# A change to a kernel

A Trainium2 kernel in raw Bass. Each change is traced through the code before it is run; then its result is given, and at the end why.

## The inputs

From the reference program:

~~~python
D_MODEL = 1024
BATCH = 1
SEQ = 512
DEPTH = 2
CHUNK = 64
Q_BLOCK = 128
N_MIXERS = 2
ATTN_HEADS = 8
ATTN_HEAD_DIM = 64
ATTN_WIDTH = ATTN_HEADS * 2 * ATTN_HEAD_DIM
ROPE_DIM = ATTN_HEAD_DIM // 4
ROPE_THETA = 500000.0
CONV_WIDTH = 3
CONV_CH = D_MODEL
D_FF = -(-8 * D_MODEL // (3 * 256)) * 256
ALPHA = (2 * DEPTH) ** 0.25
BETA = (8 * DEPTH) ** -0.25
N_ATTN_LAYERS = (DEPTH + 1) // 2
N_CONV_LAYERS = DEPTH // 2
LN_EPS = 1e-5
NEG_INF = -1e30
DEPTH_2 = 1
N_HEADS_ATTN = 8
N_KV_HEADS = 2
HEAD_DIM_ATTN = 64
ATTN_GROUP = N_HEADS_ATTN // N_KV_HEADS
WINDOW = 128
ATTN_BLOCK = WINDOW
N_REL_BUCKETS = 32
REL_MAX_DISTANCE = 128
N_HEADS_MLSTM = 4
HEAD_DIM_MLSTM = 128
MLSTM_CHUNK = 64
CONV_WIDTH_2 = 5
ATTN_Q_W = N_HEADS_ATTN * HEAD_DIM_ATTN
ATTN_KV_W = N_KV_HEADS * HEAD_DIM_ATTN
MLSTM_W = N_HEADS_MLSTM * HEAD_DIM_MLSTM
MLSTM_GATE_W = 2 * 2 * N_HEADS_MLSTM
MERGE_W = 2 * D_MODEL
D_IN_PROJ = sum(IN_SPLITS)
N_GROUPS = 4
EXPERTS_PER_GROUP = 8
TOP_K_EXPERT = 2
def setup_inputs(seed=0):
    out = dict(first_inputs(seed))
    for name, value in second_inputs(seed + 1).items():
        if name != "x":
            out[name + "_2"] = value
    return out
def setup_inputs(seed=0):
    import zlib
    import numpy as np
    out = dict(_drawn_inputs(seed))
    spreads = {}
    factors = {'attn_lambda_q2': 5.712,
     'attn_subln_g': 2.909,
     'norm1_g_2': 3.376,
     'attn_q_gain_2': 6.664,
     'attn_k_gain_2': 7.375,
     'attn_sink_2': 8.0,
     'mlstm_conv_b_2': 18.733,
     'mlstm_out_gain_2': 4.933,
     'merge_b_2': 7.072,
     'norm2_g_2': 2.704,
     'b_router_group_2': 3.343,
     'b_router_expert_2': 3.149}
    for name, (base, spread) in spreads.items():
        noise = np.random.default_rng([zlib.crc32(name.encode()), seed]).standard_normal(out[name].shape)
        drawn = base * np.exp(spread * noise) if base else spread * noise
        out[name] = __import__('jax').numpy.asarray(drawn.astype(out[name].dtype))
    for name, factor in factors.items():
        out[name] = (out[name] * factor).astype(out[name].dtype)
    return out
~~~

## The kernel

This version passes the check below. Parts that the changes do not touch are left out, as marked.

~~~python
import math
from contextlib import ExitStack, contextmanager
import numpy as np
import concourse.bass as bass
from concourse import mybir
F32 = mybir.dt.float32
F32R = mybir.dt.float32r
I32 = mybir.dt.int32
U32 = mybir.dt.uint32
ALU = mybir.AluOpType
ACT = mybir.ActivationFunctionType
AX_X = mybir.AxisListType.X
P = 128
SEQ = 512
TILES = SEQ // P
D = 1024
DC = D // P
BANKF = 512
# ... lines 19 to 45 left out
GROUPS2, EXPERTS, D_EXP = 4, 32, 512
EPG = EXPERTS // GROUPS2
TOP = 2
ROUTE = EXPERTS + GROUPS2
HALFB = P // 2
MORE = 16
UNITS = EXPERTS + MORE
PAIRS = UNITS // 2
SLOTS = 12
ROUND = 8388608.0
# ... lines 56 to 72 left out
class Count:
    def __init__(self, sem):
        self.sem, self.start, self.n, self.first = sem, 0, 0, 0
    def add(self, k=1):
        self.n += k
        return self.now
    @property
    def now(self):
        return self.start + self.n
    def mod(self, m):
        return (self.first + self.n) % m
@contextmanager
def turns(eng, n, per):
    if isinstance(n, int) and n < 1:
        return
    first = {c: c.now for c in per}
    with eng.Fori(0, n) as i:
        for c, k in per.items():
            c.start, c.n, c.first = i * k + first[c], 0, first[c]
# ... lines 92 to 94 left out
    for c, k in per.items():
        c.start, c.n, c.first = first[c] + n * k, 0, first[c] + n * k
# ... lines 97 to 103 left out
def build(nc, A, out):
    ctx = ExitStack()
    with ctx:
        base = (nc.sbuf_base + 63) // 64 * 64
        at = [base]
        def place(name, shape, dt, where=at):
            size = int(np.prod(shape[1:])) * 4
            t = nc.alloc_sbuf_tensor_at(name, shape, dt, offset=where[0])
            where[0] += (size + 31) // 32 * 32
            return t
        def sem(name):
            return ctx.enter_context(nc.semaphore(name))
# ... lines 116 to 118 left out
        xhi = place("xhi", [P, DC, SEQ], F32R)
        xlo = place("xlo", [P, DC, SEQ], F32R)
# ... lines 121 to 123 left out
        gb = place("gb", [P, 2, D], F32)
        ident = place("ident", [P, P], F32)
# ... lines 126 to 204 left out
        rwraw = place("rwraw", [P, DC, ROUTE], F32, ar)
        rwhi = place("rwhi", [P, DC, ROUTE], F32R, ar)
        rwlo = place("rwlo", [P, DC, ROUTE], F32R, ar)
        ae = [arena]
        wexp = [place(f"wexp{n}", [P, 4 * BANKF], F32, ae) for n in range(SLOTS - 1)]
        ar = ae
        rwraw = place("rwraw", [P, DC, ROUTE], F32, ar)
        rwhi = place("rwhi", [P, DC, ROUTE], F32R, ar)
        rwlo = place("rwlo", [P, DC, ROUTE], F32R, ar)
        assert ar[0] <= nc.sbuf_usable_end
        ae = [base]
        xg = place("xg", [P, D], F32, ae)
        mx = place("mx", [P, DC, P], F32, ae)
        gsil = place("gsil", [P, D_EXP], F32, ae)
        mh = place("mh", [P, D_EXP], F32, ae)
        mhT = place("mhT", [P, D_EXP // P, P], F32, ae)
        assert ae[0] <= base + RING * 2 * BANKF * 4
        ae = [base + RING * 2 * BANKF * 4]
        wexp.append(place(f"wexp{SLOTS - 1}", [P, 4 * BANKF], F32, ae))
        ybuf = place("ybuf", [P, D], F32, ae)
        el = place("el", [P, TILES, EXPERTS], F32, ae)
        em = place("em", [P, TILES, EXPERTS], F32, ae)
# ... lines 227 to 241 stand in the diff
        mark = place("mark", [P, 1], F32, ae)
        be = place("be", [P, UNITS + 4], I32, ae)
        befl = place("befl", [P, MORE, EXPERTS], F32, ae)
        bef = place("bef", [P, MORE + 4], F32, ae)
        assert ae[0] <= base + 3 * RING * 2 * BANKF * 4
# ... lines 247 to 254 stand in the diff
        relrows = nc.dram_tensor("relrows", [HEADS, P * NREL], F32, kind="Internal").ap()
        y2d = nc.dram_tensor("y2d", [TOP * SEQ, D], F32, kind="Internal").ap()
        x2d = nc.dram_tensor("x2d", [SEQ, D], F32, kind="Internal").ap()
        ps = ctx.enter_context(nc.psum_tensor("ps", [P, 8, BANKF], F32))
        w_loaded = [sem(f"w_loaded{s}") for s in range(RING)]
        w_hi = sem("w_hi")
        w_lo = sem("w_lo")
# ... lines 262 to 347 left out
        hm_gain = sem("hm_gain")
        ym_hi = sem("ym_hi")
        ym_lo = sem("ym_lo")
        u_sum = sem("u_sum")
        u_hi = sem("u_hi")
        u_lo = sem("u_lo")
        x2_stored = [sem(f"x2_stored{n}") for n in range(2)]
# ... lines 355 to 367 stand in the diff
        idx_now = sem("idx_now")
        xg_in = sem("xg_in")
        xg_turned = sem("xg_turned")
        mx_ready = sem("mx_ready")
        g_silu = sem("g_silu")
        h_ready = sem("h_ready")
# ... lines 374 to 384 left out
        cut = gb[:, 1, 0:2 * P].rearrange("p (d t) -> p d t", d=2)
        relkept = qkT[:, HEADS:2 * HEADS, :]
        otok = qk[:, :, :, :].rearrange("p a t n -> p (a t n)").rearrange("p (b d) -> p b d", d=D)
        wq = A["attn_w_qkv"][0].rearrange("(k p) n -> p k n", p=P)
        wo = A["attn_w_o"][0].rearrange("(k p) n -> p k n", p=P)
        block = ctx.enter_context(nc.Block())
        @block.sync
        def _(sp):
# ... lines 393 to 406 left out
            def moe_loads(sp):
                wx = A["l_expert"]
# ... lines 409 to 417 left out
                more = sp.value_load(be[0:1, UNITS:UNITS + 1], min_val=EXPERTS // 2 - 1, max_val=PAIRS - 1)
                def expert(n):
                    return sp.value_load(be[0:1, bass.ds(n, 1)], min_val=0, max_val=EXPERTS - 1)
# ... lines 421 to 423 left out
                for t in range(TILES):
                    for k in range(TOP):
# ... lines 426 to 449 left out
            def ffn_stream(layer):
                wg = A["ffn_w_gate"][layer].rearrange("(k p) n -> p k n", p=P)
                wu = A["ffn_w_up"][layer].rearrange("(k p) n -> p k n", p=P)
                wd = A["ffn_w_down"][layer].rearrange("(k p) n -> p k n", p=P)
# ... lines 454 to 458 left out
            wc = A["conv_w_in"][0].rearrange("(k p) (three n) -> p k three n", p=P, three=3)
            looped(DC, lambda g, u, s: [(wraw[:, s, :, part * P:(part + 1) * P], wc[:, 2 * u:2 * u + 2, part, bass.ds(g * P, P)])
                                        for part in range(3)])
            rows_stream(A["conv_w_out"][0].rearrange("(k p) n -> p k n", p=P), DC, DC, (1, 0))
            ffn_stream(1)
            w2 = A["w_in_2"][0].rearrange("(k p) n -> p k n", p=P)
# ... lines 465 to 479 left out
            wba = A["w_branch_attn_2"][0].rearrange("(k p) n -> p k n", p=P)
            wbm = A["w_branch_mlstm_2"][0].rearrange("(k p) n -> p k n", p=P)
# ... lines 482 to 484 left out
            rows_stream(A["w_out_2"][0].rearrange("(k p) n -> p k n", p=P), DC, RING, (0, 1))
# ... lines 486 to 488 left out
        def _(act):
            loads = [Count(w_loaded[s]) for s in range(RING)]
            hi, step = Count(w_hi), Count(act_step)
# ... lines 492 to 494 left out
            def split(cols=BANKF, dmas=1, behind=RING, dst=None):
                s = hi.mod(RING)
                act.wait_ge(w_loaded[s], loads[s].add(16 * dmas))
                if dst is None and hi.first + hi.n >= RING:
# ... lines 499 to 501 left out
            def xt_split(t):
                for b in range(2):
                    act.wait_ge(xt_full, xthi.now + 1)
                    act.copy(xhi[:, 4 * b:4 * b + 4, t * P:(t + 1) * P],
                             ps[:, 2 * t + b, :].rearrange("p (c n) -> p c n", c=4)).then_inc(xt_hi, 1)
                    xthi.add()
            def roots(t, kinds):
                for kind in kinds:
                    act.wait_ge(ms_ready, sd.now + 1)
                    act.activation(rstd[:, t:t + 1], mv[:, t, 1:2], ACT.Sqrt, bias=epsc[:, kind:kind + 1],
                                   scale=1.0 if kind == 0 else 1.0 / D).then_inc(sd_ready, 1)
# ... lines 513 to 524 left out
            act.dma_start(ident[:, :], A["c_ident"]).then_inc(const_in, 16)
            act.dma_start(hres[:, :, :], A["x"][0].rearrange("(t p) d -> p t d", p=P)).then_inc(x_in, 16)
            act.dma_start(cosx[:, :, :, :], A["c_cos"]).then_inc(const_in, 16)
            act.dma_start(sinx[:, :, :, :], A["c_sin"]).then_inc(const_in, 16)
            for n, name in enumerate(("q1", "k1", "q2", "k2")):
                act.dma_start(lamv[:, n, :], A[f"attn_lambda_{name}"][0].partition_broadcast(P)).then_inc(const_in, 16)
            act.dma_start(gsub[:, 0:1], A["attn_subln_g"][0].rearrange("(e a) -> e a", a=1)).then_inc(const_in, 16)
            act.dma_start(gb[:, 0, :], A["ln1_g"][0].partition_broadcast(P)).then_inc(gb_in, 16)
            act.dma_start(gb[:, 1, :], A["ln1_b"][0].partition_broadcast(P)).then_inc(gb_in, 16)
            act.dma_start(rows[0:BUCKETS + 1, 0, 0:HEADS], A["l_rel_table"]).then_inc(rel_in, 16)
            act.dma_start(rows[0:BUCKETS + 1, 1, :], A["c_buckets"]).then_inc(rel_in, 16)
# ... lines 536 to 551 left out
            for k in range(U1 + 4):
# ... lines 553 to 569 left out
                if k >= 4:
                    u = k - 4
                    b, h = divmod(u, HEADS)
# ... lines 573 to 581 left out
            for b in range(TILES):
                act.wait_ge(on_turned, b + 1)
                act.activation(xhi[:, :, b * P:(b + 1) * P].rearrange("p (b c) n -> p b c n", b=2),
                               ps[:, 2 * b:2 * b + 2, :].rearrange("p b (c n) -> p b c n", c=4),
                               ACT.Identity, scale=gsub[:, 1:2]).then_inc(oh_ready, 1)
# ... lines 587 to 590 left out
            def next_norm(g, b):
                act.dma_start(gb[:, 0, :], g.partition_broadcast(P)).then_inc(gb_in, 16)
                if b is not None:
                    act.dma_start(gb[:, 1, :], b.partition_broadcast(P)).then_inc(gb_in, 16)
# ... lines 595 to 610 left out
            def ffn(next_split, kinds=(0,)):
# ... lines 612 to 616 left out
                first = hi.now - RING
                for _ in range(FC - 3 * RING):
                    split()
                for i in range(RING):
                    act.wait_ge(w_used, first + 2 * (i + 1))
# ... lines 622 to 627 left out
            next_norm(A["ln2_g"][0], A["ln2_b"][0])
            ffn(lambda: split(cols=3 * P, dmas=3, behind=2 * RING))
            next_norm(A["ln1_g"][1], A["ln1_b"][1])
            for k in range(3):
                act.dma_start(cw[:, k, :], A["l_conv_w"][:, k, :]).then_inc(cw_in, 16)
# ... lines 633 to 641 left out
            next_norm(A["ln2_g"][1], A["ln2_b"][1])
            act.dma_start(g3[:, :], A["norm1_g_2"][0].partition_broadcast(P)).then_inc(g3_in, 16)
            ffn(lambda: split(behind=2 * RING), (0, 1))
            act.dma_start(gb[:, 0, :], A["norm2_g_2"][0].partition_broadcast(P)).then_inc(gb_in, 16)
            act.dma_start(gwraw[:, :, :], A["w_in_2"][0].rearrange("(k p) n -> p k n", p=P)[:, :, COL_GATE:COL_MG]).then_inc(gw_in, 16)
            act.dma_start(vecs[:, :], A["l_vecs"]).then_inc(vec_in, 16)
            act.dma_start(cut[:, :, :], A["c_cut"]).then_inc(vec_in, 16)
# ... lines 649 to 661 left out
            for d in range(2):
                f = slice(64 * d + 32, 64 * d + 36)
                act.wait_ge(gate_arg, d + 1)
                act.activation(rows[f, 1, :], rows[f, 1, :], ACT.Exp).then_inc(gate_exp, 1)
            for d in range(2):
                f = slice(64 * d + 32, 64 * d + 36)
# ... lines 668 to 671 left out
            first = used.now
            left = [4 * len(PARTS) - (RING - 1)]
            def side_kept(g):
                act.wait_ge(w_used, first + 4 * (g + 1))
# ... lines 676 to 682 left out
            def keep_probs(j):
                n, h = divmod(j, HEADS)
# ... lines 685 to 689 left out
            for k in range(U1 + 2):
# ... lines 691 to 694 left out
                if k < U1:
                    n, h = divmod(k, HEADS)
# ... lines 697 to 719 left out
            for u in range(2 * MH):
                h, d = divmod(u, 2)
# ... lines 722 to 725 left out
                for si in range(TILES):
# ... lines 727 to 731 left out
                    dia = slice(si * P, (si + 1) * P)
# ... lines 733 to 737 left out
            act.wait_ge(hm_gain, 1)
            act.copy(xhi[:, 4:8, :], scr4).then_inc(ym_hi, 1)
            for half in range(2):
                for _ in range(RING):
                    split()
                act.wait_ge(u_sum, half + 1)
                act.copy(uhi[:, 4 * half:4 * half + 4, :], mgs[:, 4 * half:4 * half + 4, :]).then_inc(u_hi, 1)
# ... lines 745 to 751 stand in the diff
                act.wait_ge(xn_ready, 32 + 2 * (t + 1))
                act.dma_start(x2d[t * P:(t + 1) * P, :], scr[:, t % 2, :]).then_inc(x2_stored[t % 2], 16)
            norm_tail(lambda: None, (1,), split_tile=split_and_store)
            act.wait_ge(e_arg, 1)
            act.activation(earg[:, :, :], earg[:, :, :], ACT.Exp).then_inc(e_exp, 1)
            act.wait_ge(routed, 1)
            more = act.value_load(be[0:1, UNITS:UNITS + 1], min_val=EXPERTS // 2 - 1, max_val=PAIRS - 1)
# ... lines 759 to 773 left out
        def _(pool):
# ... lines 775 to 815 left out
            pool.tensor_copy(xhi[:, 0:4, :], q2T[:, :, :]).then_inc(ya_hi, 1)
            pool.wait_ge(ya_hi, 1)
            pool.tensor_tensor(xlo[:, 0:4, :], q2T[:, :, :], xhi[:, 0:4, :].bitcast(F32), ALU.subtract).then_inc(ya_lo, 1)
# ... lines 819 to 821 left out
            pool.wait_ge(route_in, 48)
            pool.tensor_copy(rwhi[:, :, :], rwraw[:, :, :]).then_inc(pool_step, 1)
            pool.wait_ge(pool_step, 4)
            pool.tensor_tensor(rwlo[:, :, :], rwraw[:, :, :], rwhi[:, :, :].bitcast(F32), ALU.subtract).then_inc(rw_split, 1)
# ... lines 826 to 835 left out
            more = pool.value_load(be[0:1, UNITS:UNITS + 1], min_val=EXPERTS // 2 - 1, max_val=PAIRS - 1)
            last_token, last_row = pool.to_reg(SEQ - 1), pool.to_reg(TOP * SEQ - 1)
            steps = Count(idx_now)
            def column(m, n):
# ... lines 840 to 843 left out
                pool.tensor_tensor(mark[:, :], ident[:, 0:1], ident[:, 0:1], ALU.mult).then_inc(idx_now, 1)
# ... lines 845 to 864 left out
        def _(dve):
            step = Count(dve_step)
# ... lines 867 to 869 left out
            def run(ins, count=step):
                ins.then_inc(count.sem, 1)
                dve.wait_ge(count.sem, count.add())
            relk = Count(rel_kept)
            def xt_low(t):
                for b in range(2):
                    dve.wait_ge(xt_hi, xtlo.now + 1)
                    hiv, lov = (x[:, 4 * b:4 * b + 4, t * P:(t + 1) * P] for x in (xhi, xlo))
# ... lines 878 to 883 left out
            def ln_rest(t, last=None):
# ... lines 885 to 889 left out
                run(dve.scalar_tensor_tensor(h, h, mv[:, t, 0:1], gb[:, 0, :], ALU.subtract, ALU.mult))
                dve.wait_ge(sd_ready, ms.now)
                run(dve.reciprocal(rstd[:, t:t + 1], rstd[:, t:t + 1]))
                for a in range(2):
                    c = slice(a * BANKF, (a + 1) * BANKF)
                    run(dve.scalar_tensor_tensor(h[:, c], h[:, c], rstd[:, t:t + 1], gb[:, 1, c], ALU.mult, ALU.add), last or xn)
# ... lines 896 to 953 left out
            run(dve.tensor_reduce(lams[:, 0:2], lamv[:, 0::2, :], AX_X, ALU.add), lp)
# ... lines 955 to 960 left out
            def peak(u):
# ... lines 962 to 965 left out
                run(dve.tensor_reduce(nmax[:, u % 2, :], ps[:, bk:bk + 2, 0:nk], AX_X, ALU.max, negate=True), mx)
# ... lines 967 to 976 left out
            def keep_o(u):
                b, h = divmod(u, HEADS)
# ... lines 979 to 992 left out
            def scale_o(b):
                oh = otok[:, b, :].rearrange("p (h e) -> p h e", e=P)
                run(dve.tensor_tensor(oh, oh, orstd[:, b * HEADS:(b + 1) * HEADS].unsqueeze(2).to_broadcast([P, HEADS, P]), ALU.mult), onr)
            def o_low(b):
                dve.wait_ge(oh_ready, b + 1)
                hiv = xhi[:, :, b * P:(b + 1) * P].rearrange("p (b c) n -> p b c n", b=2)
                lov = xlo[:, :, b * P:(b + 1) * P].rearrange("p (b c) n -> p b c n", b=2)
# ... lines 1000 to 1034 left out
            per_step = {step: 4}
# ... lines 1036 to 1050 left out
            def rms_scale(t, gain):
# ... lines 1052 to 1054 left out
                for a in range(2):
                    c = slice(a * BANKF, (a + 1) * BANKF)
                    run(dve.scalar_tensor_tensor(x[:, c], h[:, c], rstd[:, t:t + 1], gain[:, c], ALU.mult, ALU.mult), xn)
            def both_norms(t):
                ln_rest(t, last=step)
# ... lines 1060 to 1068 left out
            def head_norm(v, s, n, cols):
                run(dve.tensor_tensor(s, v, v, ALU.mult))
                run(dve.tensor_reduce(ds2[:, 0:n], s, AX_X, ALU.add))
# ... lines 1072 to 1074 left out
                return ds2[:, 0:n].unsqueeze(2).to_broadcast([P, n, DH2])
# ... lines 1076 to 1099 left out
            for d in range(2):
                f = slice(64 * d + 32, 64 * d + 36)
# ... lines 1102 to 1110 left out
            def gate_scan(d):
                f, i = slice(64 * d + 32, 64 * d + 36), slice(64 * d, 64 * d + 4)
# ... lines 1113 to 1121 left out
            def conv(n):
                m, c = divmod(n, MH)
# ... lines 1124 to 1126 left out
                for k in range(1, TAPS):
                    run(dve.scalar_tensor_tensor(y, cpad[m][:, c, k:k + SEQ], tap(k), y, ALU.mult, ALU.add), cv if k == TAPS - 1 else step)
# ... lines 1129 to 1131 left out
            first = used.now
            mx2, pr2 = Count(c2_max), Count(c2_prob)
            dve.wait_ge(relb_in, 16 * HEADS)
            for k in range(U1):
                n, h = divmod(k, HEADS)
# ... lines 1137 to 1139 left out
                q = slice(k % 2, k % 2 + 1)
                if ENDED.get(k) == KM:
                    dve.wait_ge(w_used, first + 4)
                    for b in range(MH):
                        run(dve.tensor_copy(cpad[1][:, b, PADT:PADT + SEQ], ps[:, 4 + b, :]), bf)
                if ENDED.get(k) == VM:
                    dve.wait_ge(w_used, first + 8)
# ... lines 1147 to 1169 left out
            for u in range(2 * MH):
                h, d = divmod(u, 2)
                if d == 0:
                    dve.wait_ge(st_full, h + 1)
                for si in range(TILES):
# ... lines 1175 to 1182 left out
                    run(dve.scalar_tensor_tensor(scr4[:, si, t0:t1], ps[:, si, t0:t1], float(P) ** -0.5, wt[:, n % 2, t0:t1],
# ... lines 1184 to 1193 left out
                for t in range(TILES):
                    dst = hacc[:, t, h, :]
                    cnt = nk_ if t == TILES - 1 else step
# ... lines 1197 to 1203 left out
            run(dve.tensor_reduce(ds2[:, 0:16], s3, AX_X, ALU.add))
# ... lines 1205 to 1207 left out
            run(dve.tensor_tensor(hv, hv, ds2[:, 0:16].unsqueeze(2).to_broadcast([P, 16, P]), ALU.mult))
# ... lines 1209 to 1211 left out
            for h in range(MH):
                run(dve.tensor_scalar(scr4[:, h, :], ps[:, h, :], vecs[:, V_OG + h:V_OG + h + 1], None, ALU.mult),
                    hg if h == MH - 1 else step)
            dve.wait_ge(ym_hi, 1)
            run(dve.tensor_tensor(xlo[:, 4:8, :], scr4, xhi[:, 4:8, :].bitcast(F32), ALU.subtract), Count(ym_lo))
# ... lines 1217 to 1226 left out
            def add_half(t, a):
                c = slice(a * BANKF, (a + 1) * BANKF)
# ... lines 1229 to 1234 left out
                    run(dve.tensor_tensor_reduce(x, h, h, 1.0, 0.0, ALU.mult, ALU.add, mv[:, t, 0:1]))
                else:
                    run(dve.tensor_tensor_reduce(x, h, h, 1.0, mv[:, t, 0:1], ALU.mult, ALU.add, mv[:, t, 1:2]), ms)
            def add_rest(t):
                if t == 0:
                    dve.wait_ge(gb_in, gbs.add(16))
                rms_scale(t, gb[:, 0, :])
# ... lines 1242 to 1248 stand in the diff
            col = lambda v, n: v.unsqueeze(2).to_broadcast([P, TILES, n])
            R = lambda n: rs[:, n, 0, :]
            M1 = 1024.0
            def first_max(v, n, top, at, tmp, mask):
                run(dve.tensor_reduce(top, v, AX_X, ALU.max))
                run(dve.tensor_tensor(tmp, v, col(top, n), ALU.is_lt))
                run(dve.scalar_tensor_tensor(tmp, tmp, M1, tok4(iota[:, 0:n], n), ALU.mult, ALU.add))
                run(dve.tensor_reduce(at, tmp, AX_X, ALU.min))
                run(dve.tensor_tensor(mask, tok4(iota[:, 0:n], n), col(at, n), ALU.is_equal))
            first_max(gl[:, :, :], GROUPS2, R(0), R(1), g16[:, 0, :, :], g16[:, 1, :, :])
            run(dve.tensor_scalar(g16[:, 2, :, :], g16[:, 1, :, :], 1.0, HUGE, ALU.subtract, ALU.mult))
            wide = lambda v: v.rearrange("p t g -> p (t g)").unsqueeze(2).to_broadcast([P, TILES * GROUPS2, EPG])
            fold = lambda v: v.rearrange("p t (g e) -> p (t g) e", e=EPG)
            run(dve.tensor_tensor(fold(em[:, :, :]), fold(el[:, :, :]), wide(g16[:, 1, :, :]), ALU.mult))
            run(dve.tensor_tensor(fold(em[:, :, :]), fold(em[:, :, :]), wide(g16[:, 2, :, :]), ALU.add))
            first_max(em[:, :, :], EXPERTS, R(2), R(3), et[:, :, :], pick[:, 0, :, :])
# ... lines 1265 to 1270 stand in the diff
            run(dve.tensor_reduce(R(6), earg[:, 1:5, :].rearrange("p g t -> p t g"), AX_X, ALU.add))
            run(dve.tensor_scalar(R(7), earg[:, 0, :], 1.0, None, ALU.add))
            run(dve.tensor_tensor(R(6), R(6), R(7), ALU.mult))
# ... lines 1274 to 1296 stand in the diff
            run(dve.scalar_tensor_tensor(RR(14), RR(9), float(EXPERTS - 1), RR(10), ALU.add, ALU.add))
            run(dve.tensor_tensor(RR(14), RR(14), mine, ALU.subtract))
            run(dve.tensor_tensor(RR(14), RR(14), RR(13), ALU.mult))
            run(dve.tensor_tensor(RR(11), RR(14), mine, ALU.add))
            run(dve.tensor_scalar(RR(15), RR(11), 0.5, -0.25, ALU.mult, ALU.add))
            run(dve.tensor_scalar(RR(15), RR(15), ROUND, None, ALU.add))
# ... lines 1303 to 1308 stand in the diff
            run(dve.tensor_reduce(bef[one, 0:MORE], befl[one, :, :], AX_X, ALU.add))
            run(dve.tensor_copy(be[one, 0:EXPERTS], iota[one, 0:EXPERTS]))
            run(dve.tensor_scalar(be[one, EXPERTS:UNITS], bef[one, 0:MORE], float(EXPERTS - 1), None, ALU.min))
            half_up = bef[one, MORE:MORE + 1]
# ... lines 1313 to 1330 stand in the diff
            run(dve.tensor_copy(idx[:, :, 0:PAIRS], slots[:, :, :]), Count(routed))
            more = dve.value_load(be[0:1, UNITS:UNITS + 1], min_val=EXPERTS // 2 - 1, max_val=PAIRS - 1)
            def hidden(n):
                dve.wait_ge(g_silu, n + 1)
                dve.wait_ge(m_used, n * SLOTS + 8)
                if not isinstance(n, int) or n > 0:
                    dve.wait_ge(h_turned, n)
# ... lines 1338 to 1352 left out
            for t in range(TILES):
                dve.wait_ge(y_in[t], 32)
                for k in range(TOP):
                    run(dve.scalar_tensor_tensor(hres[:, t, :], wexp[2 * t + k][:, 0:D],
                                                 wk[:, k, t:t + 1], hres[:, t, :], ALU.mult, ALU.add), xn if k else step)
        @block.tensor
        def _(pe):
# ... lines 1360 to 1364 left out
            def three(dst, ahi, alo, bhi, blo, start, stop):
                pe.matmul(dst, ahi, bhi, start=start, stop=False)
                pe.matmul(dst, ahi, blo, start=False, stop=False)
                return pe.matmul(dst, alo, bhi, start=False, stop=stop)
            def turn(t, src):
                for c in range(DC):
                    mm = pe.transpose(ps[:, 2 * t + c // 4, (c % 4) * P:(c % 4 + 1) * P], src[:, c * P:(c + 1) * P], ident[:, :])
# ... lines 1372 to 1374 left out
            def turn_normed(t, source=None):
                src = source(t) if source else hres[:, t, :]
                for b in range(2):
                    pe.wait_ge(xn_ready, xnr.add())
                    for c in range(4 * b, 4 * b + 4):
                        mm = pe.transpose(ps[:, 2 * t + b, (c % 4) * P:(c % 4 + 1) * P], src[:, c * P:(c + 1) * P], ident[:, :])
                    mm.then_inc(xt_full, 1)
                    xt.add()
            def token_group(cols=BANKF, chunks=DC):
                par = free.mod(2)
                for u in range(chunks // 2):
# ... lines 1386 to 1389 left out
                    for c in range(2):
                        k = 2 * u + c
                        for t in range(TILES):
                            tok = slice(t * P, (t + 1) * P)
                            mm = three(ps[:, 4 * par + t, 0:cols], xhi[:, k, tok], xlo[:, k, tok],
# ... lines 1395 to 1397 left out
            def feature_group(banks, chunks=DC, first=0):
                par = free.mod(2)
                if free.first + free.n >= 2:
                    pe.wait_ge(acc_free, free.now - 1)
                for u in range(chunks // 2):
# ... lines 1403 to 1406 left out
                    for c in range(2):
                        k = 2 * u + c
                        for b in range(banks):
                            f = slice(b * P, (b + 1) * P)
                            mm = three(ps[:, 4 * par + b, :], whi[:, s, c, f], wlo[:, s, c, f],
                                       xhi[:, first + k, :], xlo[:, first + k, :], k == 0, k == chunks - 1)
# ... lines 1413 to 1421 left out
            def row_sums(ahi, alo, chunks, extra, source=None, ready=None, halves=(1, 0), order=(0, 1, 2, 3), middle=RING):
                tail = RING + len(extra)
                def products(t, half, k0, bhi, blo):
                    for c in range(2):
                        tok = slice(t * P, (t + 1) * P)
                        mm = three(ps[:, 2 * t + half, :], ahi[:, k0 + c, tok], alo[:, k0 + c, tok],
# ... lines 1428 to 1431 left out
                late = (free.first + free.n - 1) % 2
# ... lines 1433 to 1476 left out
            for h in range(HEADS):
                mm = pe.matmul(ps[:, h, :], rows[0:BUCKETS + 1, 0, h:h + 1].to_broadcast([BUCKETS + 1, P]),
# ... lines 1479 to 1487 left out
            for g in range(6):
# ... lines 1489 to 1492 left out
                if 1 <= g <= 4:
                    q = g - 1
                    pe.wait_ge(rope_done, q + 1)
                    for c in range(4):
                        for t in range(TILES):
                            mm = pe.transpose(ps[:, 4 * (q % 2) + c, t * P:(t + 1) * P],
                                              qk[:, q % 2, t, c * P:(c + 1) * P], ident[:, :])
                    mm.then_inc(qk_turned, 1)
            pe.wait_ge(acc_free, 6)
            def scores(u):
                b, h = divmod(u, HEADS)
# ... lines 1504 to 1506 left out
                for c in range(2):
                    part = slice(c * DH, (c + 1) * DH)
# ... lines 1509 to 1511 left out
            def turn_probs(u):
# ... lines 1513 to 1515 left out
                for j in range(u // HEADS + 1):
                    mm = pe.transpose(ps[:, 4 + u % 2, j * P:(j + 1) * P], attn[:, u % 2, j * P:(j + 1) * P], ident[:, :])
                mm.then_inc(a_turned, 1)
            def values(u):
                b, h = divmod(u, HEADS)
# ... lines 1521 to 1536 left out
            for b in range(TILES):
                pe.wait_ge(on_ready, b + 1)
                for h in range(HEADS):
                    mm = pe.transpose(ps[:, 2 * b + h // 4, (h % 4) * P:(h % 4 + 1) * P], otok[:, b, h * P:(h + 1) * P], ident[:, :])
                mm.then_inc(on_turned, 1)
            pe.wait_ge(acc_free, free.now)
            row_sums(xhi, xlo, DC, list(zip(wo_hi, wo_lo)), halves=(0, 1), ready=lambda k, t: pe.wait_ge(ol_ready, t + 1))
# ... lines 1544 to 1551 left out
            def token_cols(cols):
                if free.first + free.n >= 2:
# ... lines 1554 to 1558 left out
            def part(g, u, c, banks, token=False):
# ... lines 1560 to 1562 left out
                for b in range(4):
# ... lines 1564 to 1568 left out
                    f = slice(b * P, (b + 1) * P)
                    if token:
                        mm = three(ps[:, banks + b, :], xhi[:, k, f], xlo[:, k, f], whi[:, s, c, :], wlo[:, s, c, :], k == 0, k == DC - 1)
                    else:
                        mm = three(ps[:, banks + b, :], whi[:, s, c, f], wlo[:, s, c, f], xhi[:, k, :], xlo[:, k, :], k == 0, k == DC - 1)
# ... lines 1574 to 1582 left out
            for c in range(4):
                for t in range(TILES):
                    mm = pe.transpose(ps[:, 4 + c, t * P:(t + 1) * P], qn[:, t, c * P:(c + 1) * P], ident[:, :])
# ... lines 1586 to 1591 left out
            for v in range(KVH):
                for t in range(TILES):
                    mm = pe.transpose(ps[:, 4 + v, t * P:(t + 1) * P], kd[:, (t * KVH + v) * P:(t * KVH + v + 1) * P], ident[:, :])
            mm.then_inc(n2_turned, 1)
            pe.wait_ge(gw_split, 1)
            for k in range(DC):
                mm = three(ps[:, 6, :], gwhi[:, k, :, :].rearrange("p q h -> p (q h)"), gwlo[:, k, :, :].rearrange("p q h -> p (q h)"),
                           xhi[:, k, :], xlo[:, k, :], k == 0, k == DC - 1)
# ... lines 1600 to 1603 left out
            for k in range(U1 + 2):
                if k < U1:
                    n, h = divmod(k, HEADS)
                    lo_, hi_ = max(n - 1, 0), min(n + 2, TILES)
                    half = slice((h % 2) * DH2, (h % 2 + 1) * DH2)
# ... lines 1609 to 1614 left out
                if 1 <= k <= U1:
                    j = k - 1
                    n, h = divmod(j, HEADS)
# ... lines 1618 to 1623 left out
                    for m in range(hi_ - lo_):
                        mm = pe.transpose(ps[:, 2, m * P:(m + 1) * P], sc2(j, (m + 1) * P)[:, m * P:(m + 1) * P], ident[:, :])
                    mm.then_inc(c2_turned, 1)
                if k >= 2:
                    j = k - 2
                    n, h = divmod(j, HEADS)
# ... lines 1630 to 1638 left out
                if ENDED.get(k) == VM:
                    pe.wait_ge(gate_rows, 2)
                    for n, src in enumerate((arow, nmrow)):
                        pe.wait_ge(bank_free, 4 * VM + n + 1)
                        for t in range(TILES):
                            mm = pe.transpose(ps[:, 4 + n, t * 68:(t + 1) * 68], src[0:68, t * P:(t + 1) * P], ident[0:68, 0:68])
# ... lines 1645 to 1652 left out
            for u in range(2 * MH):
                h, d = divmod(u, 2)
# ... lines 1655 to 1664 left out
                for bank in (4, 5):
                    mm = pe.matmul(ps[:, bank, :], ident[0:68, r:r + 1].to_broadcast([68, P]), negM[0:68, :],
                                   start=True, stop=(bank == 4))
                for t in range(TILES):
                    mm = pe.matmul(ps[:, 5, t * P:(t + 1) * P], ident[:, :], cut[:, d, :], start=False, stop=(t == TILES - 1))
# ... lines 1670 to 1680 left out
            for h in range(MH):
                for t in range(TILES):
                    mm = pe.transpose(ps[:, h, t * P:(t + 1) * P], hacc[:, t, h, :], ident[:, :])
            mm.then_inc(hm_turned, 1)
            pe.wait_ge(ya_lo, 1)
            pe.wait_ge(ym_lo, 1)
            for half in range(2):
                for branch in range(2):
                    feature_group(4, 4, 4 * branch)
            row_sums(uhi, ulo, DC, [], normed, halves=(0, 1), middle=2,
# ... lines 1691 to 1715 stand in the diff
            def expert_pass(bank, stat, k, chunks, s, at, inc=False):
                for half in range(2):
                    mm = pe.matmul(ps[rows_of[half], bank, :], stat[:, k, rows_of[half]],
                                   wexp[s + half][:, at:at + BANKF], start=(k == 0), stop=(k == chunks - 1))
                    if inc:
                        mm.then_inc(m_used, 1)
            def hidden(n):
# ... lines 1723 to 1732 left out
            def turn_tokens(n):
                pe.wait_ge(xg_in, n * 16 + 16)
                for c in range(DC):
                    mm = pe.transpose(ps[:, 4 + c // 4, (c % 4) * P:(c % 4 + 1) * P], xg[:, c * P:(c + 1) * P], ident[:, :])
                mm.then_inc(xg_turned, 1)
            def turn_hidden(n):
                pe.wait_ge(h_ready, n + 1)
                for c in range(D_EXP // P):
                    mm = pe.transpose(ps[:, 6, c * P:(c + 1) * P], mh[:, c * P:(c + 1) * P], ident[:, :])
# ... lines 1742 to 1768 left out
def buckets():
    rel = np.arange(NREL) - (2 * P - 1)
    half, exact = BUCKETS // 2, BUCKETS // 4
    n = np.abs(rel)
    nf = np.maximum(n, 1).astype(np.float32)
    large = exact + (np.log(nf / np.float32(exact)) / np.float32(math.log(128 / exact))
                     * np.float32(half - exact)).astype(np.int32)
    large = np.minimum(large, half - 1)
    b = np.where(rel > 0, half, 0) + np.where(n < exact, n, large)
    m = np.zeros((BUCKETS + 1, NREL), np.float32)
    inside = n <= P
    m[b[inside], np.nonzero(inside)[0]] = 1.0
    m[BUCKETS, ~inside] = 1.0
    return m
def cut():
    s, t = np.arange(P)[:, None], np.arange(P)[None, :]
# ... lines 1785 to 1795 stand in the diff
    inv = np.float32(500000.0) ** (-np.arange(0, ROPE, 2, dtype=np.float32) / np.float32(ROPE))
    ang = (pos[:, None] * inv[None, :]).astype(np.float32)
    lay = lambda a: np.ascontiguousarray(
        np.repeat(a.astype(np.float32).reshape(TILES, P, 1, HALF), 8, axis=2).transpose(1, 0, 2, 3))
    return {
        "c_ident": np.eye(P, dtype=np.float32),
        "c_cos": lay(np.cos(ang)),
        "c_sin": lay(np.sin(ang)),
        "c_buckets": buckets(),
        "c_cut": cut(),
        "c_route": route_constants(),
    }
def layout(v):
    v = {k: np.ascontiguousarray(a) for k, a in v.items()}
    v["l_conv_w"] = np.ascontiguousarray(v["conv_w"][0].reshape(3, DC, P).transpose(2, 0, 1))
    col = lambda a: a.reshape(-1, P).T
    vec = np.zeros((P, 96), np.float32)
    vec[:, V_QG] = np.tile(v["attn_q_gain_2"][0], 2)
    vec[:, V_KG] = np.tile(v["attn_k_gain_2"][0], 2)
# ... lines 1815 to 1823 left out
    v["l_router"] = np.concatenate([v["w_router_expert_2"][0], v["w_router_group_2"][0]], axis=1)
    v["l_router_b"] = np.concatenate([v["b_router_expert_2"][0], v["b_router_group_2"][0]])
    v["l_rel_table"] = np.concatenate([v["rel_bias_table_2"], np.full((1, HEADS), NEG, np.float32)])
    gate, up = (v.pop(f"w_expert_{n}_2")[0].reshape(EXPERTS, 2, 4, P, D_EXP).transpose(0, 1, 3, 2, 4) for n in ("gate", "up"))
    down = v.pop("w_expert_down_2")[0].reshape(EXPERTS, 2, 2, P, D).transpose(0, 1, 3, 2, 4)
    flat = lambda a: a.reshape(EXPERTS, 2, P, 4 * D_EXP)
    v["l_expert"] = np.concatenate([np.stack([flat(gate), flat(up)], axis=2).reshape(EXPERTS, 4, P, 4 * D_EXP), flat(down)], axis=1)
    v.update(constants())
    return v
def kernel(**inputs):
# ... lines 1834 to 1836 left out
    arrays = layout({name: np.asarray(a) for name, a in inputs.items()})
    A = {name: nc.dram_tensor(name, a.shape, mybir.dt.from_np(a.dtype), kind="ExternalInput").ap()
         for name, a in arrays.items()}
    out = nc.dram_tensor("y", (1, SEQ, D), F32, kind="ExternalOutput").ap()
    build(nc, A, out)
    result = run_bass_kernel_spmd(nc, [arrays], core_ids=[0])
    return result.results[0]["y"]
~~~

## The check

Each version is built for the chip and then run in the instruction-level simulator with its race detector on. The run must end, and the outputs must be finite and agree with the reference within bounds. A version can fail by a data race, a semaphore race, a deadlock, NaN or inf, wrong values, a read of memory that it has not written, or a refusal by the build. The simulator fills memory that was never written with NaN and refuses most reads of bytes that still belong to an earlier tile.

## Change 1, to the kernel above

~~~diff
--- before.py
+++ after.py
@@ -227,15 +227,18 @@
         et = place("et", [P, TILES, EXPERTS], F32, ae)
         pick = place("pick", [P, TOP, TILES, EXPERTS], F32, ae)
         both = place("both", [P, TILES, EXPERTS], F32, ae)
-        cum = place("cum", [P, TILES, EXPERTS], F32, ae)
+        eboth = place("eboth", [P, TOP, TILES * EXPERTS], F32, ae)
         blkcnt = place("blkcnt", [P, 6, EXPERTS], F32, ae)
         gl = place("gl", [P, TILES, GROUPS2], F32, ae)
         g16 = place("g16", [P, 3, TILES, GROUPS2], F32, ae)
         earg = place("earg", [P, 5, TILES], F32, ae)
         rs = place("rs", [P, 16, TOP, TILES], F32, ae)
         wk = place("wk", [P, TOP, TILES], F32, ae)
-        sel = place("sel", [P, 2, P], F32, ae)
-        blk1 = place("blk1", [P, 2, 2, PAIRS], F32, ae)
+        sel = place("sel", [P, TOP * TILES, P], F32, ae)
+        blk1 = place("blk1", [P, TOP * TILES, 2, PAIRS], F32, ae)
+        same = place("same", [P, TOP * TILES, PAIRS], F32, ae)
+        upto = place("upto", [P, TILES, EXPERTS], F32, ae)
+        lgT = place("lgT", [P, SEQ], F32, ae)
         slots = place("slots", [P, 2, PAIRS], F32, ae)
         idx = place("idx", [P, 2, PAIRS + 4], U32, ae)
         nowi = place("nowi", [P, 2, 2], U32, ae)
@@ -247,8 +250,8 @@
         iota = gb[:, 1, 256:384]
         before = gb[:, 1, 384:512]
         ones = gb[:, 1, 512:640]
-        tokid = gb[:, 1, 640:648]
-        rbias = gb[:, 1, 648:648 + ROUTE]
+        tokid = gb[:, 1, 640:656]
+        rbias = gb[:, 1, 656:656 + ROUTE]
         g3 = place("g3", [P, D], F32, [af[0]])
         assert af[0] + 4096 <= nc.sbuf_usable_end and max(ad[0], at2[0], am[0]) <= nc.sbuf_usable_end
         assert max(aa[0], af[0], ac[0]) <= nc.sbuf_usable_end, (aa[0], af[0], nc.sbuf_usable_end)
@@ -355,13 +358,15 @@
         route_in = sem("route_in")
         rw_split = sem("rw_split")
         logits_full = sem("logits_full")
+        logits_kept = sem("logits_kept")
+        logits_turned = sem("logits_turned")
+        counted = sem("counted")
         e_arg = sem("e_arg")
         e_exp = sem("e_exp")
         picked = sem("picked")
         ranks_full = sem("ranks_full")
         sel_ready = sem("sel_ready")
         slots_full = sem("slots_full")
-        sel_used = sem("sel_used")
         routed = sem("routed")
         m_loaded = [sem(f"m_loaded{n}") for n in range(SLOTS)]
         m_used = sem("m_used")
@@ -745,7 +750,7 @@
             for _ in range(RING):
                 split()
             act.dma_start(rwraw[:, :, :], A["l_router"].rearrange("(k p) n -> p k n", p=P)).then_inc(route_in, 16)
-            act.dma_start(gb[:, 1, 256:648], A["c_route"]).then_inc(route_in, 16)
+            act.dma_start(gb[:, 1, 256:656], A["c_route"]).then_inc(route_in, 16)
             act.dma_start(rbias, A["l_router_b"].partition_broadcast(P)).then_inc(route_in, 16)
             def split_and_store(t):
                 xt_split(t)
@@ -1242,7 +1247,9 @@
             norm_stage(DC, add_half, add_rest, tail=RING)
             dve.wait_ge(route_in, 48)
             dve.wait_ge(logits_full, 1)
-            lg = ps[:, 0, 0:TILES * ROUTE].rearrange("p (t n) -> p t n", n=ROUTE)
+            run(dve.tensor_copy(lgT[0:ROUTE, :], ps[0:ROUTE, 0, :]), Count(logits_kept))
+            dve.wait_ge(logits_turned, 1)
+            lg = ps[:, 1, 0:TILES * ROUTE].rearrange("p (t n) -> p t n", n=ROUTE)
             tok4 = lambda v, n: v.unsqueeze(1).to_broadcast([P, TILES, n])
             run(dve.tensor_tensor(el[:, :, :], lg[:, :, 0:EXPERTS], tok4(rbias[:, 0:EXPERTS], EXPERTS), ALU.add))
             run(dve.tensor_tensor(gl[:, :, :], lg[:, :, EXPERTS:ROUTE], tok4(rbias[:, EXPERTS:ROUTE], GROUPS2), ALU.add))
@@ -1265,6 +1272,9 @@
             run(dve.scalar_tensor_tensor(em[:, :, :], pick[:, 0, :, :], -HUGE, em[:, :, :], ALU.mult, ALU.add))
             first_max(em[:, :, :], EXPERTS, R(4), R(5), et[:, :, :], pick[:, 1, :, :])
             run(dve.tensor_tensor(both[:, :, :], pick[:, 0, :, :], pick[:, 1, :, :], ALU.add), Count(picked))
+            run(dve.tensor_tensor(upto[:, 1, :], both[:, 0, :], both[:, 1, :], ALU.add))
+            run(dve.tensor_tensor(upto[:, 2, :], upto[:, 1, :], both[:, 2, :], ALU.add))
+            run(dve.tensor_tensor(upto[:, 3, :], upto[:, 2, :], both[:, 3, :], ALU.add), Count(counted))
             run(dve.tensor_tensor(earg[:, 1:5, :].rearrange("p g t -> p t g"), gl[:, :, :], col(R(0), GROUPS2), ALU.subtract))
             run(dve.tensor_tensor(earg[:, 0, :], R(4), R(2), ALU.subtract), Count(e_arg))
             dve.wait_ge(e_exp, 1)
@@ -1274,23 +1284,29 @@
             run(dve.reciprocal(wk[:, 0, :], R(6)))
             run(dve.tensor_tensor(wk[:, 1, :], wk[:, 0, :], earg[:, 0, :], ALU.mult))
             dve.wait_ge(ranks_full, 1)
-            run(dve.tensor_copy(cum[:, :, :], ps[:, 1, 0:TILES * EXPERTS].rearrange("p (t e) -> p t e", e=EXPERTS)))
-            c_ = ps[:, 2, 0:EXPERTS]
-            run(dve.tensor_scalar(blkcnt[:, 0, :], c_, float(HALFB), None, ALU.is_gt))
-            for m in range(2, SEQ // HALFB):
-                run(dve.scalar_tensor_tensor(blkcnt[:, 0, :], c_, float(m * HALFB), blkcnt[:, 0, :], ALU.is_gt, ALU.add))
+            cum = ps[:, 2, 0:TILES * EXPERTS]
+            def whole(v, scale, shift, first=None):
+                if first:
+                    run(dve.tensor_scalar(v, *first))
+                    run(dve.tensor_scalar(v, v, shift, ROUND, ALU.add, ALU.add))
+                else:
+                    run(dve.tensor_scalar(v, v, scale, shift, ALU.mult, ALU.add))
+                    run(dve.tensor_scalar(v, v, ROUND, None, ALU.add))
+                run(dve.tensor_scalar(v, v, -ROUND, None, ALU.add))
+            whole(blkcnt[:, 0, :], None, -(HALFB + 1.0) / (2 * HALFB), (ps[:, 3, 0:EXPERTS], 1.0, 1.0 / HALFB, ALU.max, ALU.mult))
             run(dve.memset(blkcnt[:, 1, :], 0.0))
             run(dve.tensor_tensor_scan(blkcnt[:, 2, :], blkcnt[:, 0, :], blkcnt[:, 1, :], 0.0, ALU.add, ALU.add))
             run(dve.tensor_tensor(blkcnt[:, 3, :], blkcnt[:, 2, :], blkcnt[:, 0, :], ALU.subtract))
             RR = lambda n: rs[:, n, :, :]
-            for k in range(TOP):
-                run(dve.tensor_tensor(et[:, :, :], pick[:, k, :, :], cum[:, :, :], ALU.mult))
-                run(dve.tensor_reduce(rs[:, 8, k, :], et[:, :, :], AX_X, ALU.add))
-                run(dve.tensor_tensor(et[:, :, :], pick[:, k, :, :], tok4(blkcnt[:, 3, :], EXPERTS), ALU.mult))
-                run(dve.tensor_reduce(rs[:, 9, k, :], et[:, :, :], AX_X, ALU.add))
-            run(dve.tensor_scalar(RR(10), RR(8), float(HALFB), None, ALU.is_ge))
-            for m in range(2, SEQ // HALFB):
-                run(dve.scalar_tensor_tensor(RR(10), RR(8), float(m * HALFB), RR(10), ALU.is_ge, ALU.add))
+            flat = lambda v: v.rearrange("p k t e -> p k (t e)")
+            mine2 = eboth[:, :, :]
+            run(dve.tensor_tensor(mine2, flat(pick[:, :, :, :]), cum.unsqueeze(1).to_broadcast([P, TOP, TILES * EXPERTS]), ALU.mult))
+            run(dve.tensor_reduce(RR(8), mine2.rearrange("p k (t e) -> p k t e", e=EXPERTS), AX_X, ALU.add))
+            run(dve.tensor_tensor(mine2.rearrange("p k (t e) -> p (k t) e", e=EXPERTS), pick[:, :, :, :].rearrange("p k t e -> p (k t) e"),
+                                  blkcnt[:, 3, :].unsqueeze(1).to_broadcast([P, TOP * TILES, EXPERTS]), ALU.mult))
+            run(dve.tensor_reduce(RR(9), mine2.rearrange("p k (t e) -> p k t e", e=EXPERTS), AX_X, ALU.add))
+            run(dve.tensor_copy(RR(10), RR(8)))
+            whole(RR(10), 1.0 / HALFB, -(HALFB - 1.0) / (2 * HALFB))
             run(dve.scalar_tensor_tensor(RR(12), RR(10), -float(HALFB), RR(8), ALU.mult, ALU.add))
             mine = rs[:, 3:6:2, 0, :]
             run(dve.tensor_scalar(RR(13), RR(10), 1.0, None, ALU.min))
@@ -1303,6 +1319,17 @@
             run(dve.tensor_scalar(RR(15), RR(15), -ROUND, None, ALU.add))
             run(dve.scalar_tensor_tensor(RR(14), RR(15), -2.0, RR(11), ALU.mult, ALU.add))
             run(dve.scalar_tensor_tensor(RR(12), RR(14), float(HALFB), RR(12), ALU.mult, ALU.add))
+            sr = Count(sel_ready)
+            n8 = TOP * TILES
+            to8 = lambda v: v.rearrange("p k t -> p (k t)")
+            run(dve.tensor_tensor(same[:, :, :], iota[:, 0:PAIRS].unsqueeze(1).to_broadcast([P, n8, PAIRS]),
+                                  to8(RR(15)).unsqueeze(2).to_broadcast([P, n8, PAIRS]), ALU.is_equal))
+            for m in range(2):
+                run(dve.tensor_tensor(blk1[:, :, m, :], same[:, :, :],
+                                      tokid[:, m * n8:(m + 1) * n8].unsqueeze(2).to_broadcast([P, n8, PAIRS]), ALU.mult))
+            for k in range(TOP):
+                run(dve.tensor_tensor(sel[:, k * TILES:(k + 1) * TILES, :], iota[:, :].unsqueeze(1).to_broadcast([P, TILES, P]),
+                                      rs[:, 12, k, :].unsqueeze(2).to_broadcast([P, TILES, P]), ALU.is_equal), sr)
             one = slice(0, 1)
             run(dve.tensor_tensor(befl[one, :, :], iota[one, 0:MORE].unsqueeze(2).to_broadcast([1, MORE, EXPERTS]),
                                   blkcnt[one, 2, :].unsqueeze(1).to_broadcast([1, MORE, EXPERTS]), ALU.is_ge))
@@ -1313,18 +1340,8 @@
             run(dve.tensor_scalar(half_up, blkcnt[one, 2, EXPERTS - 1:EXPERTS], 0.5, 0.25, ALU.mult, ALU.add))
             run(dve.tensor_scalar(half_up, half_up, ROUND, None, ALU.add))
             run(dve.tensor_scalar(be[one, UNITS:UNITS + 1], half_up, -ROUND, float(EXPERTS // 2 - 1), ALU.add, ALU.add))
-            sr = Count(sel_ready)
-            for n in range(TOP * TILES):
-                k, t = divmod(n, TILES)
-                if n >= 2:
-                    dve.wait_ge(sel_used, n - 1)
-                run(dve.tensor_scalar(sel[:, n % 2, :], iota[:, :], rs[:, 12, k, t:t + 1], None, ALU.is_equal))
-                for m in range(2):
-                    run(dve.tensor_scalar(blk1[:, n % 2, m, :], iota[:, 0:PAIRS], rs[:, 15, k, t:t + 1],
-                                          tokid[:, (k * TILES if m else 0) + t:(k * TILES if m else 0) + t + 1],
-                                          ALU.is_equal, ALU.mult), sr if m else step)
             dve.wait_ge(slots_full, 1)
-            run(dve.tensor_copy(slots[:, :, :], ps[:, 3, 0:2 * PAIRS].rearrange("p (m b) -> p m b", m=2)))
+            run(dve.tensor_copy(slots[:, :, :], ps[:, 4, 0:2 * PAIRS].rearrange("p (m b) -> p m b", m=2)))
             run(dve.tensor_scalar(blk1[:, 0, :, :], slots[:, :, :], 0.0, 4096.0, ALU.is_equal, ALU.mult))
             run(dve.scalar_tensor_tensor(slots[:, :, :], slots[:, :, :], -1.0, blk1[:, 0, :, :], ALU.add, ALU.add))
             run(dve.memset(idx[:, :, PAIRS:PAIRS + 4], 4095))
@@ -1691,25 +1708,26 @@
                      ready=lambda k, t: pe.wait_ge(u_lo, k // 4 + 1))
             pe.wait_ge(xt_lo, xlow.now)
             pe.wait_ge(rw_split, 1)
+            for k in range(DC):
+                mm = three(ps[0:ROUTE, 0, :], rwhi[:, k, :], rwlo[:, k, :], xhi[:, k, :], xlo[:, k, :], k == 0, k == DC - 1)
+            mm.then_inc(logits_full, 1)
+            pe.wait_ge(logits_kept, 1)
             for t in range(TILES):
-                tok = slice(t * P, (t + 1) * P)
-                for k in range(DC):
-                    mm = three(ps[:, 0, t * ROUTE:(t + 1) * ROUTE], xhi[:, k, tok], xlo[:, k, tok],
-                               rwhi[:, k, :], rwlo[:, k, :], k == 0, k == DC - 1)
-            mm.then_inc(logits_full, 1)
+                mm = pe.transpose(ps[:, 1, t * ROUTE:(t + 1) * ROUTE], lgT[0:ROUTE, t * P:(t + 1) * P], ident[0:ROUTE, 0:ROUTE])
+            mm.then_inc(logits_turned, 1)
             pe.wait_ge(picked, 1)
-            for t in range(TILES):
-                for n in range(t + 1):
-                    pe.matmul(ps[:, 1, t * EXPERTS:(t + 1) * EXPERTS], before if n == t else ones, both[:, n, :],
-                              start=(n == 0), stop=(n == t))
-            for n in range(TILES):
-                mm = pe.matmul(ps[:, 2, 0:EXPERTS], ones, both[:, n, :], start=(n == 0), stop=(n == TILES - 1))
-            mm.then_inc(ranks_full, 1)
+            every = both[:, :, :].rearrange("p t e -> p (t e)")
+            pe.matmul(ps[:, 2, 0:TILES * EXPERTS], before, every, start=True, stop=False)
+            pe.wait_ge(counted, 1)
+            pe.matmul(ps[:, 2, EXPERTS:2 * EXPERTS], ones, both[:, 0, :], start=False, stop=False)
+            pe.matmul(ps[:, 2, 2 * EXPERTS:TILES * EXPERTS], ones, upto[:, 1:3, :].rearrange("p t e -> p (t e)"), start=False, stop=True)
+            pe.matmul(ps[:, 3, 0:EXPERTS], ones, upto[:, 3, :], start=True, stop=True).then_inc(ranks_full, 1)
             for n in range(TOP * TILES):
-                pe.wait_ge(sel_ready, n + 1)
-                mm = pe.matmul(ps[:, 3, 0:2 * PAIRS], sel[:, n % 2, :], blk1[:, n % 2, :, :].rearrange("p m b -> p (m b)"),
+                if n % TILES == 0:
+                    pe.wait_ge(sel_ready, n // TILES + 1)
+                mm = pe.matmul(ps[:, 4, 0:2 * PAIRS], sel[:, n, :], blk1[:, n, :, :].rearrange("p m b -> p (m b)"),
                                start=(n == 0), stop=(n == TOP * TILES - 1))
-                mm.then_inc(sel_used if n < TOP * TILES - 1 else slots_full, 1)
+            mm.then_inc(slots_full, 1)
             pe.wait_ge(routed, 1)
             more = pe.value_load(be[0:1, UNITS:UNITS + 1], min_val=EXPERTS // 2 - 1, max_val=PAIRS - 1)
             rows_of = (slice(0, HALFB), slice(HALFB, P))
@@ -1785,11 +1803,12 @@
     return np.ascontiguousarray(np.stack([np.where(t < s, NEG, 0.0), np.where(t > s, NEG, 0.0)], axis=1).astype(np.float32))
 def route_constants():
     i = np.arange(P)
-    a = np.zeros((P, 392), np.float32)
+    a = np.zeros((P, 400), np.float32)
     a[:, 0:P] = i
     a[:, P:2 * P] = i[:, None] < i
     a[:, 2 * P:3 * P] = 1.0
-    a[:, 3 * P:3 * P + TOP * TILES] = i[:, None] + P * np.arange(TOP * TILES) + 1
+    a[:, 3 * P:3 * P + TOP * TILES] = i[:, None] + P * (np.arange(TOP * TILES) % TILES) + 1
+    a[:, 3 * P + TOP * TILES:] = i[:, None] + P * np.arange(TOP * TILES) + 1
     return a
 def constants():
     pos = np.arange(SEQ, dtype=np.float32)
~~~

### Trace

1. Hunks in order.
 - Placement: `cum` becomes `eboth` [P,2,128]; `sel` has 8 entries, `blk1` has 8, and `same`, `upto`, `lgT` are new.
 - `tokid` becomes gb columns 640:656 and `rbias` moves to 656:692.
 - Semaphores: `logits_kept`, `logits_turned`, `counted` are added and `sel_used` is removed.
 - ACT: the `c_route` DMA covers 256:656.
 - DVE: copies bank 0 to `lgT` and reads logits from bank 1.
 - DVE: builds `upto` and increments `counted`.
 - DVE: `whole` replaces the comparison sums for `blkcnt[:, 0]` and `RR(10)`; the k loop is merged.
 - DVE: `same`, `blk1`, `sel` are built in bulk, and slots are read from bank 4.
 - PE: logits go feature-major to bank 0 and transposes to bank 1; ranks use banks 2 and 3, slots bank 4.
 - Host: `route_constants` has 400 columns.

2. Space. Growth is eboth 512, sel 3072, blk1 1152, same 768, upto 512, lgT 2048, which is 8064 bytes. The printed tiles of the old region end at 21792: wexp 8192, ybuf 4096, then 9504 of small tiles. The new end is 29856. `xg` to `mhT` take 14336 bytes within RING * 4096, so RING is at least 4 and the limit is at least 32768. It fits by 2912 bytes or more.

3. Do the new tiles lie on ring bytes that PE still reads? `lgT` is first written after `dve.wait_ge(logits_full, 1)`. That increment sits on the last logits matmul, and the Trainium skill's TensorE page says matmuls complete in program order, so the ring reads are over. The other new tiles are written later still.

4. Constants. 400 columns fill 256:656, and 656 + 36 = 692 is below 1024. Columns 0:8 of `tokid` hold i + 128*(n%4) + 1, the old m=0 choice; columns 8:16 hold i + 128n + 1, the old m=1 choice. Both match `tokid[:, m * n8:(m + 1) * n8]`.

5. Logits. The output is ps[0:36,0,:], with stationary `rwhi[:, k, :]` of 36 columns and moving `xhi[:, k, :]` of 512: one bank. All tiles of xhi and xlo are covered by `pe.wait_ge(xt_lo, xlow.now)`. DVE copies partitions 0:36 and increments `logits_kept`. PE then transposes [36,128] blocks with `ident[0:ROUTE, 0:ROUTE]` into bank 1, and DVE waits for `logits_turned`. Partitions 36 and up of `lgT` are never read. The handshake is closed both ways.

6. Ranks. `before` times every tile starts bank 2, columns 0:128. Columns 32:64 then add both0. Columns 64:128 add upto1 = both0+both1 and upto2 = both0+both1+both2. Bank 3 takes upto3, the total. The slice `upto[:, 1:3, :]` avoids the unwritten entry 0. `start=True` on the first full-width matmul clears the bits and then sets them on all 128 columns, so the later pieces add. `counted` is waited for before any read of `upto`, and `run` waits after each producer. The prefix counts are right.

7. Removed waits. `sel_used` protected two rotating entries; now each n owns its own entry. `sel_ready` reaches 1 after entries 0..3 and 2 after 4..7, while all of `blk1` is written before either. PE waits at n=0 for 1 and at n=4 for 2. The later rewrite of `blk1[:, 0]` follows `slots_full`. No race appears.

8. Operands. `cum` is the only PSUM input of its product. Broadcasts over [P,2,128] and [P,8,32] agree in shape with `eboth`. Each `tensor_reduce` yields [P,2,4], as `RR(8)` and `RR(9)` need.

9. Does `whole` equal the old sum for block counts? The old value is the number of m in 1..7 with c > 64m, an integer from 0. The new one forms max(c,1)/64 - 65/128 = (2c-65)/128, adds ROUND, then subtracts it.
 - c=128: 191/128 = 1.49, which gives 1. The old value is 1.
 - c=65: 65/128 = 0.508, which gives 1, right.
 - c=64: 63/128 = 0.492, which gives 0, right.
 - c=1: -63/128 = -0.492. ROUND is 8388608.0 = 2^23, and fp32 values just below 2^23 are 0.5 apart. The sum 8388607.508 has neighbours 8388607.5 and 8388608.0, and the nearer is 8388607.5. Subtracting ROUND leaves -0.5, where the old code gave 0.
 The fault covers every (2c-65)/128 below -0.25, so c from 0 to 16. Whether the engine rounds between the two adds does not matter, since -65/128 + 1/64 is exact.

10. Does the surviving older use show the same fault? `RR(15)` uses 0.5*x - 0.25. At x=0 the sum is 8388607.75, an exact tie that goes to the even 8388608. That constant stays just inside the safe range; -0.492 does not.

11. `RR(10)` gets r/64 - 63/128 = (2r-63)/128.
 - r=0: -0.492, which becomes -0.5.
 - r=15: -33/128 = -0.258, which becomes -0.5.
 - r=16: -31/128 = -0.242, which becomes 0.
 - r=64: 65/128, which becomes 1.
 So the first 16 tokens of every used expert get -0.5 instead of 0. This needs no special routing: every used expert has a rank 0.

12. Follow r=0, expert 0, with RR(9)=0 (nothing precedes expert 0). RR(12) = 32. RR(13) = min(-0.5, 1) = -0.5. RR(14) = (31 - 0.5 - 0) * -0.5 = -15.25, so RR(11) = -15.25. RR(15) is about -8. `same` compares that with iota 0..23 and finds no match, so the assignment enters no slot. Other low-numbered experts give 1.5m - 15.25 - 0.5*RR(9), which also tends to be negative. Higher experts give fractional halves and colliding slots, where two token ids add up in one entry.

13. Consequence. An assignment with no slot has no scattered row in `y2d`, an Internal DRAM tensor. Empty slots become large indices through the 4096 term. The printed combine reads `wexp[2 * t + k][:, 0:D]` after `y_in[t]` for every token and both k, and adds it to `hres`. The load lines are left out, but rows of `y2d` that nobody wrote hold NaN in the simulator. No printed line fills `y2d` beforehand.

14. Competing outcomes. The total in `be[UNITS]` also shrinks by 0.5 for each expert with c at most 16, and could fall below `min_val=15` when few experts exceed 64. That depends on the data. If every lost row happened to be filled by colliding indices, the values would merely be wrong. Neither is as direct as the unwritten rows.

15. Weighing. Synchronisation, space, PSUM and the prefix counts hold. The rounding of negative fractions near 2^23 is certain on every schedule, and it drops assignments. Forecast: NaN reaches the output through rows of `y2d` never scattered; plain wrong values are the second possibility.

Verdict before the run: it produces NaN or inf (chance of passing: 5 in 100).

### Result

The version produced NaN or inf.

~~~text
NonfiniteError: y2d has 86360 nan elements, 65.887451171875%
~~~

## Trying a fix

Steps 9 and 11 to 13 found it: `ROUND` at 2^23 turns ranks 0 to 15 into -0.5, assignments lose slots, and `y2d` stays unwritten. The message's 86360 is 65.887451171875% of 131072, or 128 rows of 1024. `ROUND` must keep unit spacing below it; one constant mends both `whole` calls.

~~~diff
--- before.py
+++ after.py
@@ -53,5 +53,5 @@
 PAIRS = UNITS // 2
 SLOTS = 12
-ROUND = 8388608.0
+ROUND = 12582912.0
 HUGE = 3e38
 RING = 4
~~~

Near 1.5 * 2^23 fp32 spacing is 1 on both sides, so fractions from -0.492 up round to the old counts; no odd multiple of 1/128 is a tie. The `RR(15)` and `half_up` quarters also stay off ties. Space and semaphores are unchanged. The NaN count is 84 times 1024 plus 344 elements, not a whole number of rows, which the printed lines do not explain, so a second fault remains possible. Chance of passing: 88 in 100.

The patched version passed the check.

The pass confirms that the 2^23 constant was at fault. It does not show which `y2d` rows went unwritten: that rests on left-out scatter lines, and the printed lines do not explain why the count is not a whole number of rows. The patched version was not run on a chip. The patch cures the fault and gives up nothing of the change. It also moves `RR(15)` and `half_up`, which no run tested alone, and any left-out use of `ROUND`.

## Why change 1 failed

Adding and subtracting a constant rounds to the fp32 spacing at the sum. Just below 2^23 that is 0.5, so a fraction below -0.25 does not return to 0; around 1.5 * 2^23 it is 1 on both sides. This is fp32 arithmetic applied to the code. Before the change `is_gt` and `is_ge` counted in whole numbers. The Trainium skill's VectorE page gives FP32 compute, so a chip would misroute too.

The trace in hindsight. The forecast was right, by the real cause. Steps 9, 11 and 12 decided it, and their numbers recount: c=16 and r=15 both give -33/128. Step 2's 21792, 8064 and 29856 recount as well. Step 13 rested on left-out load and scatter lines; the message supports it by naming `y2d`, though the count is not a whole number of rows. Step 14 misstates a size: the scan total in `blkcnt[:, 2, :]` falls by 0.5 for each such expert, but `half_up` halves it, so `be[UNITS]` falls by 0.25 for each before rounding. That lowered total has the same source and is gone in the patched version, whose counts are whole again. The run shows NaN in `y2d` itself; whether it reached the output was not shown.

To carry over. When comparisons are replaced by rounding through an added fp32 constant, evaluate the smallest input: with 2^23, anything below -0.25 lands on a half-integer grid, while 1.5 * 2^23 keeps spacing 1 on both sides of zero.
